# A change to a kernel

A Trainium2 kernel in Tile. Each change is traced through the code before it is run; then its result is given, and at the end why.

## The inputs

From the reference program:

~~~python
D_MODEL = 1024
BATCH = 1
SEQ = 512
DEPTH = 2
GRID_W = 64
CTX_LEN = 256
CONV_W = 1024
CONV_K = 3
N_HEADS = 8
N_KV_HEADS = 2
HEAD_DIM = 128
GROUP = N_HEADS // N_KV_HEADS
Q_BLOCK = 128
ROPE_THETA = 10000.0
ROPE_AXIS_DIM = HEAD_DIM // 2
ROPE_PAIRS = ROPE_AXIS_DIM // 2
ATTN_SCALE = HEAD_DIM ** -0.5
GLA_HEADS = 4
GLA_DK = D_MODEL // 2
GLA_DV = D_MODEL
GLA_DKH = GLA_DK // GLA_HEADS
GLA_DVH = GLA_DV // GLA_HEADS
GLA_RANK = 16
GLA_TAU = 16.0
GLA_CHUNK = 64
N_BRANCH = 3
EPS = 1e-6
IN_SPLITS = (CONV_W, CONV_W, CONV_W, CONV_W,
             N_HEADS * HEAD_DIM, N_KV_HEADS * HEAD_DIM, N_KV_HEADS * HEAD_DIM,
             N_HEADS * HEAD_DIM,
             GLA_DK, GLA_DK, GLA_DV, GLA_RANK, GLA_RANK, GLA_DV,
             N_BRANCH * D_MODEL)
IN_WIDTH = sum(IN_SPLITS)
kernel_name = "hybrid_conv_gqa_gla_prefix_dit"
_drawn_inputs = setup_inputs
def setup_inputs(seed: int = 0) -> dict:
    key = jax.random.key(seed)
    ks = jax.random.split(key, 24)
    n = jax.random.normal
    f32 = jnp.float32
    return {
        "x": n(ks[0], (BATCH, SEQ, D_MODEL), f32),
        "c": n(ks[1], (BATCH, D_MODEL), f32),
        "ctx": n(ks[2], (BATCH, CTX_LEN, D_MODEL), f32),
        "c_ctx": n(ks[3], (D_MODEL,), f32),
        "w_ada": n(ks[4], (DEPTH, D_MODEL, 3 * D_MODEL), f32) * D_MODEL ** -0.5,
        "b_ada": 0.02 * n(ks[5], (DEPTH, 3 * D_MODEL), f32),
        "g_pre": 1.0 + 0.02 * n(ks[6], (DEPTH, D_MODEL), f32),
        "g_post": 1.0 + 0.02 * n(ks[7], (DEPTH, D_MODEL), f32),
        "w_in": n(ks[8], (DEPTH, D_MODEL, IN_WIDTH), f32) * D_MODEL ** -0.5,
        "conv_w": n(ks[9], (DEPTH, CONV_K, CONV_W), f32) * CONV_K ** -0.5,
        "q_norm_g": 1.0 + 0.02 * n(ks[10], (DEPTH, HEAD_DIM), f32),
        "k_norm_g": 1.0 + 0.02 * n(ks[11], (DEPTH, HEAD_DIM), f32),
        "w_decay_fwd": n(ks[12], (DEPTH, GLA_RANK, GLA_DK), f32) * GLA_RANK ** -0.5,
        "b_decay_fwd": 0.01 * n(ks[13], (DEPTH, GLA_DK), f32),
        "w_decay_bwd": n(ks[14], (DEPTH, GLA_RANK, GLA_DK), f32) * GLA_RANK ** -0.5,
        "b_decay_bwd": 0.01 * n(ks[15], (DEPTH, GLA_DK), f32),
        "gla_norm_g": 1.0 + 0.02 * n(ks[16], (DEPTH, GLA_DVH), f32),
        "w_br_conv": n(ks[17], (DEPTH, CONV_W, D_MODEL), f32) * CONV_W ** -0.5,
        "w_br_attn": n(ks[18], (DEPTH, N_HEADS * HEAD_DIM, D_MODEL), f32) * (N_HEADS * HEAD_DIM) ** -0.5,
        "w_br_gla": n(ks[19], (DEPTH, GLA_DV, D_MODEL), f32) * GLA_DV ** -0.5,
        "b_gate": 0.02 * n(ks[20], (DEPTH, N_BRANCH * D_MODEL), f32),
        "w_out": n(ks[21], (DEPTH, D_MODEL, D_MODEL), f32) * D_MODEL ** -0.5,
    }
def setup_inputs(seed=0):
    import zlib
    import numpy as np
    out = dict(_drawn_inputs(seed))
    spreads = {}
    factors = {'g_post': 3.634,
     'q_norm_g': 8.0,
     'k_norm_g': 8.0,
     'b_decay_fwd': 8.0,
     'b_decay_bwd': 8.0,
     'gla_norm_g': 8.0,
     'b_gate': 8.0}
    for name, (base, spread) in spreads.items():
        noise = np.random.default_rng([zlib.crc32(name.encode()), seed]).standard_normal(out[name].shape)
        drawn = base * np.exp(spread * noise) if base else spread * noise
        out[name] = __import__('jax').numpy.asarray(drawn.astype(out[name].dtype))
    for name, factor in factors.items():
        out[name] = (out[name] * factor).astype(out[name].dtype)
    return out
~~~

## The kernel

This version passes the check below. Parts that the changes do not touch are left out, as marked.

~~~python
from contextlib import ExitStack
import numpy as np
import concourse.bass as bass
import concourse.tile as tile
from concourse import mybir
from concourse._compat import with_exitstack
F32 = mybir.dt.float32
F32R = mybir.dt.float32r
BF16 = mybir.dt.bfloat16
U8 = mybir.dt.uint8
AF = mybir.ActivationFunctionType
ALU = mybir.AluOpType
AX = mybir.AxisListType
P = 128
D = 1024
NK = D // P
NLAT, NCTX = 512, 256
NT = NLAT + NCTX
DEPTH = 2
HD = 128
DVH = 256
EPS = 1e-6
SCALE = HD ** -0.5
O_CB, O_CC, O_CX, O_CZ = 0, 1024, 2048, 3072
O_Q, O_K, O_V, O_ZA = 4096, 5120, 5376, 5632
O_GQ, O_GK, O_GV, O_RF, O_ZG, O_MG = 6656, 7168, 7680, 8704, 8736, 9760
V_PRE, V_ADA, V_GATE, V_CONV, V_DF, V_DB, V_GN, V_N = 0, 8, 24, 48, 72, 76, 80, 82
PARTS = ((0, 0), (0, 1), (1, 0))
# ... lines 29 to 35 stand in the diff
    "q_tr1": (1500, 1950), "values": (1000, 1000), "weights": (1500, 1500), "scores": (2000, 2500),
    "g_r": (1920, 2400), "g_q": (1500, 1500), "g_parts": (0, 0), "g_decays": (1000, 1000), "g_k": (1500, 1500),
    "g_decays2": (0, 300), "g_v": (1500, 1500), "g_v2": (1500, 1500), "g_diag": (1500, 1500), "g_lev0": (2500, 2500),
    "g_lev": (5500, 5500), "g_fin": (1500, 562), "g_ktr": (5000, 5000), "g_qfin": (0, 800), "g_st0": (3000, 3000),
    "g_st1": (1000, 500), "g_st2": (1000, 1600), "g_outtr": (1000, 1000), "g_scaled": (1000, 1000),
    "g_outs": (1500, 1500),
}
class Unit:
# ... lines 44 to 49 stand in the diff
def weave(main, side):
    total, want = sum(s.cost for s in main), sum(s.lat for s in side)
    scale = total / max(want, 1e-9)
    out, i, done, need = [], 0, 0.0, 0.0
    for s in side:
        need += s.lat * scale
        while i < len(main) and done + 1e-6 < need:
            done += main[i].cost
            out.append(main[i])
            i += 1
        out.append(s)
    return out + main[i:]
@with_exitstack
def trunk(ctx, tc, T, out):
    nc = tc.nc
    pool = ctx.enter_context(tc.tile_pool(name="pool", bufs=1))
    psum = ctx.enter_context(tc.tile_pool(name="psum", bufs=1, space=bass.MemoryType.PSUM))
    dram = ctx.enter_context(tc.tile_pool(name="dram", bufs=1, space=bass.MemoryType.DRAM))
    ctx.enter_context(tc.manual_schedule())
# ... lines 69 to 75 stand in the diff
        return pool.tile([P, 512], dt, tag="L", bufs=3, name=name)
    def small(shape, name, bufs=2, dt=F32):
        return pool.tile(list(shape), dt, tag=name, bufs=bufs, name=name)
    def psA():
        return psum.tile([P, 1024], F32, tag="A", bufs=3, name="psA")
    def psB():
        return psum.tile([P, 512], F32, tag="B", bufs=2, name="psB")
    mm, act, dve, pl = nc.tensor.matmul, nc.scalar, nc.vector, nc.gpsimd
    load = nc.sync.dma_start
    def tt(o, a, b, op, e=dve):
        e.tensor_tensor(out=o, in0=a, in1=b, op=op)
    def sub_parts(hi, lo, src):
        act.copy(out=hi, in_=src)
        tt(lo, src, hi.bitcast(F32), ALU.subtract)
# ... lines 90 to 95 left out
    def new_raw():
        return pool.tile([P, 1024], F32, tag="raw", bufs=RAW_BUFS, name="raw")
    def tr(o, i, n=P):
        nc.tensor.transpose(o, i, ident[:n, :n])
# ... lines 100 to 110 left out
    def exp_table():
        act.activation(out=small([P, 1], "tiny", bufs=1), in_=one, func=AF.Exp)
    def unit(w, cols, k0, nk, split=True):
        n = nk * sum(c[1] for c in cols)
        def start(u):
            u.raw = new_raw()
            rv = u.raw[:, :n].rearrange("p (k c) -> p k c", k=nk)
            at = 0
            for c0, cw in cols:
                load(out=rv[:, :, at:at + cw], in_=w[k0 * P:(k0 + nk) * P, c0:c0 + cw].rearrange("(k p) c -> p k c", p=P))
                at += cw
        return Unit(start, (lambda u: split_unit(u, n, nk)) if split else None)
    def split_unit(u, n, nk):
        hl = pool.tile([P, 2, 1024], F32R, tag="hl", bufs=HL_BUFS, name="hl")
        sub_parts(hl[:, 0, :n], hl[:, 1, :n], u.raw[:, :n])
        u.val = [hl[:, s, :n].rearrange("p (k c) -> p k c", k=nk) for s in range(2)]
    def unit_a(w, c0):
# ... lines 128 to 134 stand in the diff
            segs.append((NLAT, NCTX, (hTc[kb][:, 0, :], hTc[kb][:, 1, :])))
        return segs
    def h_block(kb, tb, s):
        return hTl[kb][:, s, tb * P:(tb + 1) * P] if tb < 4 else hTc[kb][:, s, (tb - 4) * P:(tb - 3) * P]
    def gemm_a(ps, w, src, ntok, kbs=range(NK)):
        for kb in kbs:
# ... lines 141 to 145 left out
    def gemm_b(ps, u2, tb, second=False):
        for kb in range(NK):
# ... lines 148 to 151 left out
    def col_steps(u, src, ntok, evac, before=None):
        st = {}
        c = (24 * (216 + (109 if ntok > NLAT else 0))) / 4
        def piece(i):
            if i == 0:
                st["ps"] = psA()
                if before:
                    before(st)
            gemm_a(st["ps"], u.val, src, ntok, range(2 * i, 2 * i + 2))
# ... lines 161 to 166 stand in the diff
            for r0, n, ap in (
                (V_PRE, 8, T["g_pre"][l].rearrange("(r p) -> r p", p=P)),
                (V_ADA, 16, T["b_ada"][l][:2 * D].rearrange("(r p) -> r p", p=P)),
                (V_GATE, 24, T["b_gate"][l].rearrange("(r p) -> r p", p=P)),
                (V_CONV, 24, T["conv_w"][l].rearrange("t (r p) -> (t r) p", p=P)),
# ... lines 172 to 180 left out
            v = pool.tile([P, V_N], F32, tag="vec", bufs=2, name="vec")
# ... lines 182 to 186 left out
    def ada_vectors(vec, a):
        vec["a"] = a
        vec["sh"] = pool.tile([P, 2, NK], F32, tag="sh", bufs=2, name="sh")
        vec["sc"] = pool.tile([P, 2, NK], F32, tag="sc", bufs=2, name="sc")
    def ada_unit(l, cols, kb):
        def go(u):
            raw = new_raw()
# ... lines 194 to 197 left out
    def ada_rows(l, cols, r0s):
        us = [ada_unit(l, cols, kb) for kb in range(NK)]
# ... lines 200 to 233 left out
        r0, c0 = 64 * (q // 2), 256 * (q % 2)
        us, st = [], {}
# ... lines 236 to 252 left out
                dve.tensor_copy(out=mod[r0:r0 + 64, c0:c0 + 256], in_=st["ps"][r0:r0 + 64, :256])
        return ([Step(lambda i=i: piece(i), [us[i]], 800.0) for i in range(3)],
                Step(lambda: to_columns(vec, 2 * q, 2, (r0,), c0, 64 if q < 2 else P)))
    def gate_rows(l):
        def fn():
# ... lines 258 to 267 left out
        mm(pb, lhsT=ident[:, row:row + 1].to_broadcast([P, P]), rhs=mod, start=True, stop=True)
        gb[t, j] = G(name="gb")[:, :512]
        act.copy(out=gb[t, j], in_=pb)
# ... lines 271 to 279 left out
    def make_h(kb, xns, t, vec, st):
        n = P * len(xns)
        if "dve" not in st and t == 0 and kb < 2:
            if kb == 0:
                st["A"] = psA()
            ps = st["A"][:, kb * 512:(kb + 1) * 512]
        else:
# ... lines 287 to 293 stand in the diff
            dve.tensor_scalar(out=hf, in0=ps[:, :n], scalar1=sc, scalar2=sh, op0=ALU.mult, op1=ALU.add)
        else:
            act.activation(out=hf, in_=ps[:, :n], func=AF.Identity, bias=sh, scale=sc)
        act.copy(out=ht[:, 0, :], in_=hf)
        st[t, kb] = (hf, ht)
    def make_h_low(kb, t, st):
# ... lines 300 to 306 stand in the diff
        tab = {}
        slack = lambda name: SLACK[name][l]
        def tables(key):
            Cg = G(name="C")
            C, g = Cg[:, :512].rearrange("p (b d) -> p b d", b=4), Cg[:, 512:512 + P]
            load(out=g, in_=T[key + "_norm_g"][l].partition_broadcast(P))
            Sn = G(name="S")[:, :512].rearrange("p (b d) -> p b d", b=4)
            load(out=C, in_=T["cos"].rearrange("(b p) d -> p b d", p=P))
            load(out=Sn, in_=T["sin"].rearrange("(b p) d -> p b d", p=P))
            tt(C, C, g.unsqueeze(1).to_broadcast([P, 4, P]), ALU.mult, pl)
            gv = g.rearrange("p (a h d) -> p a h d", a=2, h=2)
            for b in range(4):
                dv = Sn[:, b, :].rearrange("p (a h d) -> p a h d", a=2, h=2)
                for hh in range(2):
                    tt(dv[:, :, hh, :], dv[:, :, hh, :], gv[:, :, 1 - hh, :], ALU.mult, pl)
            tab[key] = (C, Sn, g)
        def rope_heads(st, key, nt, heads, first):
            C, Sn, g = tab[key]
            ms = mean_eps(st["ss"][:, :nt * heads], nt * heads, HD)
            st["r"] = rstd_of(ms, nt * heads)
        def rotate(st, key, nt, heads):
            C, Sn, g = tab[key]
            st["xh"] = []
            for j in range(heads):
# ... lines 331 to 337 left out
                xv, tv, sv = v4(xh[:, :512]), v4(t2[:, :512]), v4(Sn.rearrange("p b d -> p (b d)"))
# ... lines 339 to 363 left out
        def burst_out(st, n, heads, extra=None):
            ps, tbs = st["ps"][n]
# ... lines 366 to 373 left out
        for g in range(2):
            kv, K = {}, {}
            us = units_b(w, [(O_K + g * HD, HD), (O_V + g * HD, HD)])
            def take_v(ps, tbs, K=K):
# ... lines 378 to 380 left out
                src = ps[:, :n * 256].rearrange("p (b c) -> p b c", c=256)[:, :, P:]
                hi, lo = (t[:, tbs[0] * P:(tbs[0] + n) * P].rearrange("p (b c) -> p b c", c=P) for t in K["v"])
# ... lines 383 to 390 left out
            def k_tr(kv=kv, K=K):
                K["k"] = (G(F32R, name="kThi"), G(F32R, name="kTlo"))
                transposed(kv["xh"][0], 6, *K["k"])
            k_step = Step(k_tr, cost=650, lat=slack("k_tr"))
            for hp in range(2):
                h0 = g * 4 + hp * 2
# ... lines 397 to 404 stand in the diff
                S.append(Step(lambda us=uq, Q=Q: burst(us, Q, [0, 1, 2, 3], 2, True), uq, 10400, slack("q")))
                S.append(Step(lambda Q=Q: burst_out(Q, len(Q["ps"]) - 1, 2), lat=0))
                if hp == 0:
                    S.append(k_step)
                S.append(Step(lambda Q=Q, nt=nt: rope_heads(Q, "q", nt, 2, 0), lat=slack("q_rope")))
# ... lines 410 to 415 left out
                def scores(n, Q=Q, K=K):
                    j, tp = n["j"], n["tp"]
                    n["pe"] = []
                    for tb in (2 * tp, 2 * tp + 1):
                        ps = psA()
                        qs = slice(tb * P, (tb + 1) * P)
# ... lines 422 to 431 left out
                def weights(n):
                    tp = n["tp"]
                    blocks = range(6) if tp < 2 else range(4, 6)
# ... lines 435 to 476 left out
    later = []
    def gla(l, nq, u_dram, vec, sz):
        w = T["w_in"][l]
        slack = lambda name: SLACK[name][l]
        nqb = nq // P
        S = []
# ... lines 483 to 502 left out
        heads = []
# ... lines 504 to 541 left out
        for h in range(4):
# ... lines 543 to 647 left out
                            dve.scalar_tensor_tensor(out=new, in0=Hd["S"][d][c], scalar=Hd["tot"][:, d, c:c + 1],
                                                     in1=ps[:, o:o + 256], op0=ALU.mult, op1=ALU.add)
# ... lines 650 to 665 left out
            def scaled(cp, Hd=Hd):
                ps, r = Hd["o", cp]
                o = L(name="on")
                for i in range(2):
                    dve.tensor_scalar(out=o[:, i * 256:(i + 1) * 256], in0=ps[:, i * 256:(i + 1) * 256],
                                      scalar1=r[:, i:i + 1], scalar2=None, op0=ALU.mult)
                Hd["on", cp] = o
            def out_tr(cp, Hd=Hd, h=h):
# ... lines 674 to 683 left out
                U = o
# ... lines 685 to 687 left out
                later.append(lambda: load(
                    out=u_dram[2 * h * P:(2 * h + 2) * P, cp * 256:(cp + 1) * 256].rearrange("(j p) t -> p j t", p=P),
                    in_=U.rearrange("p (j t) -> p j t", j=2)))
            S.append(Step(lambda Hd=Hd: decay_parts(Hd), lat=slack("g_parts")))
            S += side_cols(unit_a(w, O_GQ + h * HD), nq, evac_q, slack("g_q"))
            S.append(Step(lambda h=h, Hd=Hd: decays(h, Hd), cost=700, lat=slack("g_decays")))
# ... lines 694 to 704 stand in the diff
            if h < 3:
                S.append(Step(lambda h=h: decay_weights(h + 1, Hds[h + 1]), lat=0))
            S.append(Step(lambda f=states: f(0, 2), cost=1730, lat=slack("g_st0")))
            S.append(Step(lambda f=states: f(2, 4), cost=1730, lat=slack("g_st1")))
            S.append(Step(lambda f=states: f(4, 5), cost=870, lat=slack("g_st2")))
            ncp = nqb // 2
            for i in range(ncp + 2):
                if i >= 2:
                    S.append(Step(lambda cp=i - 2, f=out_tr: f(cp), cost=450, lat=slack("g_outtr")))
                if 1 <= i <= ncp:
                    S.append(Step(lambda cp=i - 1, f=scaled: f(cp), lat=slack("g_scaled")))
                if i < ncp:
                    S.append(Step(lambda cp=i, f=outs: f(cp), cost=2600, lat=slack("g_outs")))
# ... lines 718 to 728 stand in the diff
            def evac_c(ps, st, c=c):
                c["u"] = H(name="u")
                act.copy(out=c["u"][:, :nq], in_=ps[:, :nq])
            def evac_x(ps, st, c=c, tap=tap):
                u = c["u"]
                tt(u[:, :nq], ps[:, :nq], u[:, :nq], ALU.mult)
                c["u0"] = u
            def taps(i, c=c, tap=tap):
                u = c["u0"]
                if i == 0:
                    c["cv"] = H(name="cv")
                    pl.tensor_scalar(out=c["cv"][:, :nq], in0=u[:, :nq], scalar1=tap(1), scalar2=None, op0=ALU.mult)
                cv = c["cv"]
                for a, b in segs[i - 2:i - 1] if i >= 2 else ():
                    for o, x, w_ in ((cv[:, a + 1:b], u[:, a:b - 1], tap(0)), (cv[:, a:b - 1], u[:, a + 1:b], tap(2))):
                        dve.scalar_tensor_tensor(out=o, in0=x, scalar=w_, in1=o, op0=ALU.mult, op1=ALU.add)
            def evac_z(ps, st, c=c):
# ... lines 746 to 757 stand in the diff
                    for i, s_ in enumerate(steps):
                        s_.fn = (lambda g=s_.fn, i=i, t_=taps: (g(), t_(i)))
# ... lines 760 to 765 stand in the diff
        hi, lo = where(F32R, name="hi"), where(F32R, name="lo")
        sub_parts(hi[:, :n], lo[:, :n], src)
        return hi, lo
    def gated_y(l, nq, off, u_dram, Y):
        S = []
        for kb in range(NK):
            def before(st, kb=kb):
                st["u"] = M(name="u")
                load(out=st["u"][:, :nq], in_=u_dram[kb * P:(kb + 1) * P, :nq])
            def evac(ps, st):
                sz = M(name="sz")
                act.activation(out=sz[:, :nq], in_=ps[:, :nq], func=AF.Silu)
                tt(sz[:, :nq], sz[:, :nq], st["u"][:, :nq], ALU.mult)
# ... lines 779 to 785 stand in the diff
                s.append((NLAT, NCTX, tuple(t[:, NLAT:NT] for t in Y[kb])))
            return s
        S = []
# ... lines 789 to 803 stand in the diff
                tt(sg[:, :nq], sg[:, :nq], ps[:, :nq], ALU.mult)
# ... lines 805 to 814 stand in the diff
        for kb in range(NK):
            def evac_z(ps, st, kb=kb):
                sz[kb] = H(name="sz")
                act.activation(out=sz[kb][:, :nq], in_=ps[:, :nq], func=AF.Silu)
            early += col_steps(unit_a(w, O_ZG + kb * P), src_h, nq, evac_z)
        for nb in range(NK):
            def evac_g(ps, st, nb=nb):
                sg[nb] = H(name="sg")
                act.activation(out=sg[nb][:, :nq], in_=ps[:, :nq], func=AF.Sigmoid,
# ... lines 824 to 834 stand in the diff
                s.append((NLAT, NCTX, tuple(t[:, NLAT:NT] for t in Y[kb])))
            return s
# ... lines 837 to 850 stand in the diff
        S = []
        o0, gb, fl = {}, {}, {}
        ps0 = {}
        u0 = [unit(w, [(0, 512)], 2 * i, 2) for i in range(4)]
        u1 = [unit(w, [(512, 512)], 2 * i, 2) for i in range(4)]
        def prep_wo(u):
# ... lines 857 to 863 stand in the diff
            u.prep, u.out = prep_wo, "wo"
        def first(i):
            if i == 0:
                for tb in order:
                    if len(ps0) % 2 == 0:
                        A = psA()
# ... lines 870 to 927 left out
        at = {(3, 1): (0, 4), (4, 0): (4, 8), (4, 1): (8, 12), (5, 0): (12, 16)}
# ... lines 929 to 943 left out
    prog = []
    x1_dram = dram.tile([NLAT, D], F32, name="x1")
    vecs = [{} for _ in range(DEPTH)]
    xn = {}
    def setup():
        rows = L(name="crow")[:40, :P]
# ... lines 950 to 954 left out
        load(out=ident, in_=T["ident"])
# ... lines 956 to 959 left out
        ps = psB()
        tr(ps[:, :40], rows, 40)
        dve.tensor_copy(out=cst[:, :, 0:2], in_=ps[:, :16].rearrange("p (t k) -> p k t", t=2))
        a = pool.tile([P, V_N], F32, tag="vec", bufs=2, name="avec")[:, :24]
# ... lines 964 to 978 left out
        xn[tb] = x0[tb][:2]
    def set_masks(l0, l1):
        n = (l1 - l0) * P
        raw = M(name="mraw")[:, :n]
        pl.dma_start(out=raw, in_=T["masks"][:, l0:l1, :].rearrange("p l t -> p (l t)"))
        pl.tensor_copy(out=masks[:, l0:l1, :].rearrange("p l t -> p (l t)"), in_=raw)
    def h_steps(t, kbs, vec, on_dve=False):
        tbs = (4, 5) if t else (0, 1, 2, 3)
        st, S = {"dve": 1} if on_dve else {}, []
        for kb in kbs:
# ... lines 989 to 994 stand in the diff
        a, b = steps[::2], steps[1::2]
        return a[:1] + [x for p in zip(a[1:], b) for x in p] + b[-1:]
    v0 = vecs[0]
    sv = small_vectors(0, v0, pl.dma_start)
    prog += [Step(setup, cost=3500.0)]
    tbs = (0, 1, 2, 3, 4, 5)
    prog += [Step(lambda tb=tb: load_x0(tb), cost=1460.0) for tb in tbs[:4]]
    quarters = [ada_quarter(q, v0) for q in range(4)]
    prog[-1].opens = list(quarters[0][0][0].units)
    def norm_steps(tbs):
        S = []
        for i in range(len(tbs) + 1):
            if i < len(tbs):
                S.append(Step(lambda tb=tbs[i]: norm_x0(tb)))
# ... lines 1009 to 1023 stand in the diff
        u_att = dram.tile([D, NT], F32, name=f"u_att{l}")
        u_gla = dram.tile([D, NT], F32, name=f"u_gla{l}")
# ... lines 1026 to 1039 stand in the diff
        else:
            hs = lagged(h_steps(0, range(NK), vec))
            prog += [att.pop(0)] + hs[:6] + [C[0]] + hs[6:8] + [X[0]] + hs[8:10] + [C[1]] + hs[10:12] + [X[1]] + hs[12:14] + [C[2]] + hs[14:] + [X[2], C[3], X[3]] + Z
# ... lines 1043 to 1063 stand in the diff
            prog += w_out(l, (0, 1, 2, 3), merged, xn, [])
    units, last_use, hold = [], {}, {}
    for i, s in enumerate(prog):
        if s.opens:
            for u in s.opens:
                hold[id(u)] = i + 1
        for u in s.units:
            if id(u) not in last_use:
                units.append(u)
            last_use[id(u)] = i
    n_load = n_prep = 0
    index = {id(u): n for n, u in enumerate(units)}
    def live(i, ring):
# ... lines 1077 to 1083 stand in the diff
    clock, settled, ends = 0.0, 0, []
    dma, arrival = 0.0, {}
    def advance(i, need):
        nonlocal n_load, n_prep, settled, dma
        moved = True
        while settled < i and ends[settled] + SETTLE_NS <= clock:
# ... lines 1090 to 1131 left out
    for lev in range(7):
        m = 1 << lev
        same = (i[:, None] // (2 * m)) == (i[None, :] // (2 * m))
# ... lines 1135 to 1146 left out
    arrays, T = {}, {}
# ... lines 1148 to 1151 left out
        T[name] = nc.dram_tensor(f"in_{name}", a.shape, mybir.dt.from_np(a.dtype), kind="ExternalInput").ap()
# ... lines 1153 to 1157 left out
~~~

## The check

Each version is built for the chip and then run in the instruction-level simulator with its race detector on. The run must end, and the outputs must be finite and agree with the reference within bounds. A version can fail by a data race, a semaphore race, a deadlock, NaN or inf, wrong values, a read of memory that it has not written, or a refusal by the build. The simulator fills memory that was never written with NaN and refuses most reads of bytes that still belong to an earlier tile. Tile gives a tile its slot at its first write; tiles of one tag take their slots in the order in which the code first writes them, while other ready work may be reordered; a deadlock over slots is found when the kernel is built. The race detector takes semaphore waits and drains, with what follows from them, as order. Queue order serves between TensorE's matmuls and transposes, except in the row-tile case below; on another engine it does not order a compute instruction's write after an earlier compute instruction's read, whatever the distance. It also counts as data races, when nothing orders them, two engines on one PSUM bank and 32-partition quadrant, reads included; two matmuls from different row tiles of one tiling mode into one bank and quadrant; and two Pool instructions in which different Q7 cores both read or both write the same 16 partitions, the cores being counted from each operand's start partition. A wait on an engine's compute instruction covers its earlier compute instructions. Most reads of SBUF or PSUM bytes last written under another tensor's name are refused, padding included.

## Change 1, to the kernel above

~~~diff
--- before.py
+++ after.py
@@ -29,7 +29,8 @@
 RAW_BUFS, HL_BUFS = 3, 4
 LOAD_NS = 3500.0
 SETTLE_NS = 2500.0
-AHEAD = {"raw": RAW_BUFS, "G": 8, "hl": HL_BUFS, "wo": 4}
+AHEAD = {"raw": RAW_BUFS, "G": 7, "hl": HL_BUFS, "wo": 4, "none": 99}
+HN, NQ = NT // 2, 3
 SLACK = {
     "kv_ctx": (2400, 1500), "kv": (1500, 1200), "k_rope": (1000, 2000), "k_rot": (2500, 2500), "k_tr": (4000, 4000),
     "q_ctx": (2400, 1500), "q": (1500, 1500), "q_rope": (2500, 2500), "q_rot": (2500, 2500), "q_tr0": (5000, 5000),
@@ -44,6 +45,7 @@
     def __init__(self, load, prep=None, ring="raw", out="hl", ns=1460.0):
         self.load, self.prep, self.ring, self.out, self.ns = load, prep, ring, out, ns
         self.raw = self.val = None
+        self.until = self
 class Step:
     def __init__(self, fn, units=(), cost=1.0, lat=0.0, opens=()):
         self.fn, self.units, self.cost, self.lat, self.opens = fn, list(units), cost, lat, opens
@@ -69,7 +71,7 @@
     def H(dt=F32, name="h"):
         return pool.tile([P, NT], dt, tag="H", bufs=16, name=name)
     def G(dt=F32, name="g"):
-        return pool.tile([P, NT], dt, tag="G", bufs=16, name=name)
+        return pool.tile([P, NT], dt, tag="G", bufs=14, name=name)
     def M(dt=F32, name="m"):
         return pool.tile([P, NT], dt, tag="M", bufs=2, name=name)
     def L(dt=F32, name="l"):
@@ -128,7 +130,18 @@
         return unit(w, [(c0, P)], 0, NK)
     def units_b(w, cols):
         return [unit(w, cols, 0, 4), unit(w, cols, 4, 4)]
-    hTl, hTc = {}, {}
+    def new_h():
+        return pool.tile([P, 2 * NT], F32R, tag="hT", bufs=NK, name="hT")
+    hTl, hTc, hTa = {}, {}, {}
+    h_base = {}
+    def h_views(kb, l):
+        b = h_base[kb]
+        if l == 0:
+            hTa[kb] = b.rearrange("p (s n) -> p s n", s=2)
+            hTl[kb], hTc[kb] = hTa[kb][:, :, :NLAT], hTa[kb][:, :, NLAT:]
+        else:
+            hTl[kb] = b[:, :2 * NLAT].rearrange("p (s n) -> p s n", s=2)
+            hTc[kb] = b[:, 2 * NLAT:].rearrange("p (s n) -> p s n", s=2)
     def src_h(kb, ntok):
         segs = [(0, NLAT, (hTl[kb][:, 0, :], hTl[kb][:, 1, :]))]
         if ntok > NLAT:
@@ -161,6 +174,92 @@
             if i == 3:
                 evac(st["ps"], st)
         return [Step(lambda i=i: piece(i), [u], c) for i in range(4)]
+    TX = [{}, {}, {}, {}, {}]
+    def pair_units(wa, ca, wb, cb):
+        raws, val = [], {}
+        def start(u, w, c0):
+            u.raw = new_raw()
+            load(out=u.raw.rearrange("p (k c) -> p k c", k=NK), in_=w[:, c0:c0 + P].rearrange("(k p) c -> p k c", p=P))
+            raws.append(u.raw)
+        def blocks(raw, k):
+            return raw[:, :NQ * 256].rearrange("p (q two c) -> p q two c", q=NQ, two=2)[:, :, k, :]
+        def split(n, raw):
+            hl = pool.tile([P, 2, 1024], F32R, tag="hl", bufs=HL_BUFS, name="hl")
+            sub_parts(hl[:, 0, :n], hl[:, 1, :n], raw[:, :n])
+            return lambda kb: [hl[:, s, kb * P:(kb + 1) * P] for s in range(2)]
+        def prep_a(u):
+            val["p"] = split(NQ * 256, raws[0])
+        def prep_s(u):
+            a, b = raws
+            s1 = pool.tile([P, 2, NQ * P], F32R, tag="s1", bufs=2, name="s1")
+            f = s1[:, 1, :].bitcast(F32)
+            v = f.rearrange("p (q c) -> p q c", q=NQ)
+            tt(v, blocks(b, 0), blocks(b, 1), ALU.add, pl)
+            tt(blocks(b, 0), blocks(a, 0), blocks(b, 0), ALU.subtract, pl)
+            tt(blocks(a, 0), v, blocks(a, 0), ALU.subtract, pl)
+            tt(blocks(a, 1), blocks(a, 1), blocks(a, 0), ALU.subtract, pl)
+            sub_parts(s1[:, 0, :], s1[:, 1, :], f)
+            val["a"] = split(1024, a)
+            val["s1"] = lambda q: [s1[:, s, q * P:(q + 1) * P] for s in range(2)]
+        def prep_d(u):
+            val["d"] = split(1024, raws[1])
+        ua = Unit(lambda u: start(u, wa, ca), prep_a)
+        us = Unit(lambda u: start(u, wb, cb), prep_s)
+        ud = Unit(lambda u: None, prep_d, ring="none", ns=0.0)
+        ua.until, us.until = us, ud
+        return [ua, us, ud], val
+    def pair_steps(wa, ca, wb, cb, evac):
+        us, val = pair_units(wa, ca, wb, cb)
+        st = {}
+        qs, rest = range(NQ), range(2 * NQ, NK)
+        half = lambda kb, t: [hTa[kb][:, s, t * HN:(t + 1) * HN] for s in range(2)]
+        x = lambda i: [TX[i][q] for q in qs]
+        def run(ps, ws, xs, start=True, stop=True):
+            n = len(ws)
+            for j in range(n):
+                for z, (a, b) in enumerate(PARTS):
+                    mm(ps, lhsT=ws[j][a], rhs=xs[j][b], start=(start and j == 0 and z == 0), stop=(stop and j == n - 1 and z == 2),
+                       skip_group_check=True)
+        def plain(ps, name, t, start=False):
+            if len(rest):
+                run(ps, [val[name](kb) for kb in rest], [half(kb, t) for kb in rest], start=start)
+        def p1():
+            A = psA()
+            st["U"], st["V"] = A[:, :HN], A[:, 512:512 + HN]
+            st["ab"], st["cd"] = M(name="ab"), M(name="cd")
+            st["c"] = H(name="c")
+            run(st["U"], [val["p"](2 * q) for q in qs], [half(2 * q, 0) for q in qs])
+            act.copy(out=st["ab"][:, :HN], in_=st["U"])
+        def p2():
+            run(st["V"], [val["p"](2 * q + 1) for q in qs], [half(2 * q + 1, 0) for q in qs])
+        def p6():
+            run(st["U"], [val["a"](2 * q) for q in qs], x(2), start=False)
+            act.copy(out=st["ab"][:, HN:], in_=st["U"])
+        def r11():
+            plain(st["V"], "a", 0)
+            tt(st["c"][:, :HN], st["V"], st["ab"][:, :HN], ALU.add)
+        def p7():
+            run(st["U"], [val["d"](2 * q) for q in qs], x(3), start=False)
+            act.copy(out=st["cd"][:, :HN], in_=st["U"])
+        def p5():
+            run(st["V"], [val["s1"](q) for q in qs], x(1))
+            act.copy(out=st["cd"][:, HN:], in_=st["V"])
+            tt(st["ab"][:, HN:], st["ab"][:, HN:], st["cd"][:, HN:], ALU.add, pl)
+        def p3():
+            W = psB()[:, :HN]
+            run(W, [val["a"](2 * q + 1) for q in qs], [half(2 * q + 1, 1) for q in qs])
+            plain(W, "a", 1)
+            tt(st["c"][:, HN:], W, st["ab"][:, HN:], ALU.add)
+        def r22():
+            plain(st["V"], "d", 1)
+            tt(st["cd"][:, HN:], st["V"], st["cd"][:, :HN], ALU.add)
+        def p4():
+            run(st["U"], [val["d"](2 * q + 1) for q in qs], x(4), start=False)
+            plain(st["U"], "d", 0)
+            evac(st["c"], st["cd"][:, HN:], st["U"])
+        a, b = 9 * 173.0, 6 * 173.0
+        return [Step(p1, us[:1], a), Step(p2, us[:1], a), Step(p6, us[1:2], a), Step(r11, us[1:2], b), Step(p7, us[2:], a),
+                Step(p5, us[1:2], a), Step(p3, us[1:2], a + b), Step(r22, us[2:], b), Step(p4, us[2:], a + b)]
     def small_vectors(l, vec, start=None):
         def fn():
             rows = L(name="rows")[:V_N, :P]
@@ -287,7 +386,8 @@
             ps = psB()
         for i, xn in enumerate(xns):
             tr(ps[:, i * P:(i + 1) * P], xn[kb // 4][:, (kb % 4) * P:(kb % 4 + 1) * P])
-        ht = pool.tile([P, 2, n], F32R, tag="hTl" if t == 0 else "hTc", bufs=NK, name="hT")
+        h_views(kb, 1)
+        ht = (hTc if t else hTl)[kb]
         hf = M(name="hf")[:, :n]
         sc, sh = vec["sc"][:, t, kb:kb + 1], vec["sh"][:, t, kb:kb + 1]
         if t == 0 and (kb % 2 == 0 or "dve" in st):
@@ -300,7 +400,6 @@
         hf, ht = st[t, kb]
         tt(ht[:, 1, :], hf, ht[:, 0, :].bitcast(F32), ALU.subtract,
            dve if t == 0 and (kb % 2 == 0 or "dve" in st) else pl)
-        (hTl if t == 0 else hTc)[kb] = ht
     def attention(l, nq, u_dram):
         w = T["w_in"][l]
         S = []
@@ -397,8 +496,7 @@
                 uq = units_b(w, [(O_Q + h0 * HD, 2 * HD)])
                 Q = {}
                 nt = nq // P
-                if hp == 0:
-                    S.append(Step(lambda: tables("q"), lat=0))
+                S.append(Step(lambda: tables("q"), lat=0))
                 if nt > 4:
                     S.append(Step(lambda us=uq, Q=Q: burst(us, Q, [4, 5], 2, False), uq, 5200, slack("q_ctx")))
                     S.append(Step(lambda Q=Q: burst_out(Q, 0, 2), lat=0))
@@ -694,11 +792,15 @@
             S += side_cols(unit_a(w, O_GK + h * HD), NT, evac_k, slack("g_k"))
             S.append(Step(lambda Hd=Hd: decays2(Hd), lat=slack("g_decays2")))
             uv = units_b(w, [(O_GV + h * DVH, DVH)])
-            S.append(Step(lambda uv=uv, f=v_burst: f(uv, [4, 5], False), uv, 5200, slack("g_v")))
-            S.append(Step(lambda uv=uv, f=v_burst: f(uv, [0, 1, 2, 3], True), uv, 10400, slack("g_v2")))
             S.append(Step(diagonal, cost=1000, lat=slack("g_diag")))
             for lev in range(7):
                 S.append(Step(lambda lev=lev, f=level: f(lev), cost=1000, lat=slack("g_lev0" if lev == 0 else "g_lev")))
+                if lev == 4:
+                    S.append(Step(lambda uv=uv, f=v_burst: f(uv, [4, 5], False), uv, 5200, slack("g_v")))
+                if lev == 5:
+                    S.append(Step(lambda uv=uv, f=v_burst: f(uv, [0, 1, 2, 3], True), uv, 10400, slack("g_v2")))
+            if h == 3:
+                S[-1].last_h = True
             S.append(Step(finals, lat=slack("g_fin")))
             S.append(Step(key_tr, cost=1300, lat=slack("g_ktr")))
             S.append(Step(q_finals, lat=slack("g_qfin")))
@@ -718,11 +820,11 @@
             heads.append(S)
             S = []
         return heads
-    def conv_y(l, nq, vec, Y):
+    def conv_y(l, nq, vec, sink, kbs=range(NK)):
         w = T["w_in"][l]
         segs = [(0, NLAT)] + ([(NLAT, NT)] if nq > NLAT else [])
         S = []
-        for kb in range(NK):
+        for kb in kbs:
             c = {}
             def tap(t, kb=kb):
                 return vec["v"][:, V_CONV + t * 8 + kb:V_CONV + t * 8 + kb + 1]
@@ -746,12 +848,12 @@
                 sz = c["u"] = M(name="sz")
                 act.activation(out=sz[:, :nq], in_=ps[:, :nq], func=AF.Silu)
                 exp_table()
-            def evac_b(ps, st, c=c):
+            def evac_b(ps, st, c=c, kb=kb):
                 cv = c["cv"]
                 tt(cv[:, :nq], cv[:, :nq], ps[:, :nq], ALU.mult)
                 y = c["u"]
                 tt(y[:, :nq], cv[:, :nq], y[:, :nq], ALU.mult)
-                Y.append(split_to(y[:, :nq], nq))
+                sink(kb, y)
             for o, f in ((O_CC, evac_c), (O_CX, evac_x), (O_CZ, evac_z), (O_CB, evac_b)):
                 steps = col_steps(unit_a(w, o + kb * P), src_h, nq, f)
                 if o == O_CZ and kb > 0:
@@ -760,6 +862,74 @@
                 elif o == O_CZ:
                     steps[3].fn = (lambda g=steps[3].fn, t_=taps: (g(), [t_(i) for i in range(4)]))
                 S += steps
+        return S
+    def first_projections(vec, y_d, sg_d, z_d):
+        w = T["w_in"][0]
+        store = lambda dst, src: later.append(lambda: load(out=dst, in_=src))
+        rows = lambda kb: slice(kb * P, (kb + 1) * P)
+        def conv_pairs(kb):
+            c = {}
+            def tap(t):
+                return vec["v"][:, V_CONV + t * 8 + kb:V_CONV + t * 8 + kb + 1]
+            def evac_cx(u, d, ps):
+                tt(u[:, :HN], ps, u[:, :HN], ALU.mult)
+                tt(u[:, HN:], d, u[:, HN:], ALU.mult)
+                c["u"] = u
+            def taps(i):
+                u = c["u"]
+                if i == 0:
+                    c["cv"] = H(name="cv")
+                    pl.tensor_scalar(out=c["cv"], in0=u, scalar1=tap(1), scalar2=None, op0=ALU.mult)
+                cv = c["cv"]
+                for a, b in ((0, NLAT), (NLAT, NT))[i - 2:i - 1] if i >= 2 else ():
+                    for o, x, w_ in ((cv[:, a + 1:b], u[:, a:b - 1], tap(0)), (cv[:, a:b - 1], u[:, a + 1:b], tap(2))):
+                        dve.scalar_tensor_tensor(out=o, in0=x, scalar=w_, in1=o, op0=ALU.mult, op1=ALU.add)
+            def evac_zb(z, d, ps):
+                cv = c["cv"]
+                act.activation(out=z, in_=z, func=AF.Silu)
+                exp_table()
+                tt(cv[:, :HN], ps, cv[:, :HN], ALU.mult)
+                tt(cv[:, HN:], d, cv[:, HN:], ALU.mult)
+                tt(cv, cv, z, ALU.mult)
+                store(y_d[rows(kb), :], cv)
+            zb = pair_steps(w, O_CZ + kb * P, w, O_CB + kb * P, evac_zb)
+            for i in range(4):
+                zb[i].fn = (lambda g=zb[i].fn, i=i: (g(), taps(i)))
+            return pair_steps(w, O_CC + kb * P, w, O_CX + kb * P, evac_cx) + zb
+        def act_pairs(off, dst, func, bias_at=None):
+            S = []
+            for kb in range(0, NK, 2):
+                def evac(c, d, ps, kb=kb):
+                    e = H(name="e2")
+                    bias = (lambda k: {}) if bias_at is None else (
+                        lambda k: {"bias": vec["v"][:, bias_at + k:bias_at + k + 1]})
+                    act.activation(out=e[:, :HN], in_=ps, func=func, **bias(kb + 1))
+                    act.activation(out=e[:, HN:], in_=d, func=func, **bias(kb + 1))
+                    act.activation(out=c, in_=c, func=func, **bias(kb))
+                    exp_table()
+                    store(dst[rows(kb), :], c)
+                    store(dst[rows(kb + 1), :], e)
+                S += pair_steps(w, off + kb * P, w, off + (kb + 1) * P, evac)
+            return S
+        conv = sum((conv_pairs(kb) for kb in range(1, NK)), [])
+        gates = [act_pairs(O_MG + b * D, sg_d[b], AF.Sigmoid, V_GATE + 8 * b) for b in range(3)]
+        return conv, gates, [act_pairs(o, z, AF.Silu) for o, z in zip((O_ZA, O_ZG), z_d)]
+    def load_y(srcs, Y, spread):
+        t = {}
+        def get(kb):
+            tiles = [M(name="u") for _ in srcs]
+            for x, src in zip(tiles, srcs):
+                load(out=x, in_=src[kb * P:(kb + 1) * P, :])
+            if len(srcs) > 1:
+                tt(tiles[0], tiles[0], tiles[1], ALU.mult)
+            return tiles[0]
+        split = lambda kb: Y.append(split_to(t.pop(kb), NT))
+        S = []
+        for kb in range(NK + 1):
+            if kb < NK:
+                S.append(Step(lambda kb=kb: t.__setitem__(kb, get(kb)), cost=spread))
+            if kb > 0:
+                S.append(Step(lambda kb=kb - 1: split(kb), cost=spread))
         return S
     def split_to(src, n, where=None):
         where = where or H
@@ -779,7 +949,7 @@
                 Y.append(split_to(sz[:, :nq], nq))
             S += col_steps(unit_a(T["w_in"][l], off + kb * P), src_h, nq, evac, before)
         return S
-    def branch(l, nq, br, wname, Y, vec, mg_dram):
+    def branch(l, nq, br, wname, Y, vec, mg_dram, sg_d=None):
         def src_y(kb, ntok):
             s = [(0, NLAT, tuple(t[:, :NLAT] for t in Y[kb]))]
             if ntok > NLAT:
@@ -789,15 +959,19 @@
         for nb in range(NK):
             c = {}
             rows = slice(nb * P, (nb + 1) * P)
+            tile_of = M if sg_d is None else G
             def evac_g(ps, st, c=c, nb=nb):
                 c["sg"] = M(name="sg")
                 act.activation(out=c["sg"][:, :nq], in_=ps[:, :nq], func=AF.Sigmoid,
                                bias=vec["v"][:, V_GATE + br * 8 + nb:V_GATE + br * 8 + nb + 1])
                 if br == 0:
                     exp_table()
-            def before(st, c=c, rows=rows):
+            def before(st, c=c, rows=rows, tile_of=tile_of):
+                if sg_d is not None:
+                    c["sg"] = M(name="sg")
+                    load(out=c["sg"], in_=sg_d[rows, :])
                 if br > 0:
-                    st["m"] = M(name="m")
+                    st["m"] = tile_of(name="m")
                     load(out=st["m"][:, :nq], in_=mg_dram[br - 1][rows, :nq])
             def evac_y(ps, st, c=c, rows=rows):
                 sg = c["sg"]
@@ -805,10 +979,11 @@
                 if br > 0:
                     tt(sg[:, :nq], sg[:, :nq], st["m"][:, :nq], ALU.add)
                 later.append(lambda: load(out=mg_dram[br][rows, :nq], in_=sg[:, :nq]))
-            S += col_steps(unit_a(T["w_in"][l], O_MG + br * D + nb * P), src_h, nq, evac_g)
+            if sg_d is None:
+                S += col_steps(unit_a(T["w_in"][l], O_MG + br * D + nb * P), src_h, nq, evac_g)
             S += col_steps(unit_a(T[wname][l], nb * P), src_y, nq, evac_y, before)
         return S
-    def branch_c(l, nq, u_dram, vec, mg_dram, merged, sz):
+    def branch_c(l, nq, u_dram, vec, mg_dram, merged, sz, sg_d=None, z_d=None):
         w = T["w_in"][l]
         sg, Y = {}, {}
         early, gating, rest = [], [], []
@@ -824,11 +999,18 @@
                                bias=vec["v"][:, V_GATE + 16 + nb:V_GATE + 17 + nb])
             early += col_steps(unit_a(w, O_MG + 2 * D + nb * P), src_h, nq, evac_g)
         def gate(kb):
-            u = M(name="u")
+            u = (M if z_d is None else G)(name="u")
             load(out=u[:, :nq], in_=u_dram[kb * P:(kb + 1) * P, :nq])
+            if z_d is not None:
+                load_sz(kb)
             tt(sz[kb][:, :nq], sz[kb][:, :nq], u[:, :nq], ALU.mult)
+        def load_sz(kb):
+            sz[kb] = G(name="sz")
+            load(out=sz[kb], in_=z_d[kb * P:(kb + 1) * P, :])
         def parts(kb):
-            Y[kb] = split_to(sz[kb][:, :nq], nq, G)
+            v = new_h().rearrange("p (s n) -> p s n", s=2)
+            Y[kb] = v[:, 0, :], v[:, 1, :]
+            sub_parts(v[:, 0, :nq], v[:, 1, :nq], sz[kb][:, :nq])
         def src_y(kb, ntok):
             s = [(0, NLAT, tuple(t[:, :NLAT] for t in Y[kb]))]
             if ntok > NLAT:
@@ -837,14 +1019,19 @@
         gating = [[Step(lambda kb=kb: gate(kb)), Step(lambda kb=kb: parts(kb))] for kb in range(NK)]
         for nb in range(NK):
             def before(st, nb=nb):
-                st["m"] = M(name="m")
+                st["m"] = (M if z_d is None else G)(name="m")
                 pl.dma_start(out=st["m"][:, :nq], in_=mg_dram[1][nb * P:(nb + 1) * P, :nq])
+                if sg_d is not None:
+                    sg[nb] = G(name="sg")
+                    load(out=sg[nb], in_=sg_d[nb * P:(nb + 1) * P, :])
             def evac_y(ps, st, nb=nb):
                 t = sg[nb]
                 tt(t[:, :nq], t[:, :nq], ps[:, :nq], ALU.mult)
                 tt(st["m"][:, :nq], t[:, :nq], st["m"][:, :nq], ALU.add)
                 merged.append(split_to(st["m"][:, :nq], nq))
             rest += col_steps(unit_a(T["w_br_gla"][l], nb * P), src_y, nq, evac_y, before)
+        if z_d is not None:
+            early = [Step(lambda kb=kb: load_sz(kb)) for kb in (6, 7)]
         return early, gating, rest
     def w_out(l, order, merged, xn, h_ctx):
         w = T["w_out"][l]
@@ -857,7 +1044,8 @@
             rv = u.raw.rearrange("p (k c) -> p k c", k=2)
             u.val = []
             for k in range(2):
-                t = pool.tile([P, 2, 512], F32R, tag="hTl", bufs=NK, name="wo")
+                b = h_base[2 * u1.index(u) + k] = new_h()
+                t = b[:, :1024].rearrange("p (s n) -> p s n", s=2)
                 sub_parts(t[:, 0, :], t[:, 1, :], rv[:, k, :])
                 u.val.append(t)
         for u in u1:
@@ -989,6 +1177,48 @@
             S.append(Step(lambda kb=kb: make_h(kb, [xn[tb] for tb in tbs], t, vec, st)))
             S.append(Step(lambda kb=kb: make_h_low(kb, t, st)))
         return S
+    def raw_h(kb):
+        h_base[kb] = new_h()
+        h_views(kb, 0)
+        ps = psA()
+        for tb in range(6):
+            tr(ps[:, tb * P:(tb + 1) * P], xn[tb][kb // 4][:, (kb % 4) * P:(kb % 4 + 1) * P])
+        f = hTa[kb][:, 1, :].bitcast(F32)
+        if kb % 2:
+            act.copy(out=f, in_=ps[:, :NT])
+        else:
+            dve.tensor_copy(out=f, in_=ps[:, :NT])
+    def first_h(q, vec):
+        f = {}
+        def scaled():
+            for kb in (2 * q, 2 * q + 1):
+                f[kb] = hTa[kb][:, 1, :].bitcast(F32)
+                for t, c in ((0, slice(0, NLAT)), (1, slice(NLAT, NT))):
+                    sc, sh = vec["sc"][:, t, kb:kb + 1], vec["sh"][:, t, kb:kb + 1]
+                    dve.tensor_scalar(out=f[kb][:, c], in0=f[kb][:, c], scalar1=sc, scalar2=sh, op0=ALU.mult, op1=ALU.add)
+                act.copy(out=hTa[kb][:, 0, :], in_=f[kb])
+        def sums():
+            if q >= NQ:
+                return
+            g, h = f[2 * q], f[2 * q + 1]
+            for i in (1, 3, 2, 4):
+                TX[i][q] = H(F32R, name="tx").rearrange("p (s n) -> p s n", s=2)
+            x = lambda i: TX[i][q][:, 1, :].bitcast(F32)
+            lo, up = slice(0, HN), slice(HN, NT)
+            tt(x(1), g[:, up], g[:, lo], ALU.subtract)
+            tt(x(3), h[:, up], g[:, up], ALU.subtract)
+            tt(x(2), h[:, up], x(1), ALU.subtract)
+            tt(x(4), h[:, lo], x(2), ALU.subtract)
+        def low():
+            for kb in (2 * q, 2 * q + 1):
+                tt(hTa[kb][:, 1, :], f[kb], hTa[kb][:, 0, :].bitcast(F32), ALU.subtract)
+        def parts():
+            for i in (2, 1, 3, 4):
+                if q < NQ:
+                    v = TX[i][q]
+                    sub_parts(v[:, 0, :], v[:, 1, :], v[:, 1, :].bitcast(F32))
+                    TX[i][q] = [v[:, 0, :], v[:, 1, :]]
+        return [Step(scaled), Step(sums), Step(low), Step(parts)]
     def zipped(*lists):
         return [s for group in zip(*lists) for s in group]
     def lagged(steps):
@@ -1009,15 +1239,11 @@
             if i > 0:
                 S.append(Step(lambda tb=tbs[i - 1]: scale_x0(tb)))
         return S
-    prog += norm_steps(tbs[:4])
     ctx_loads = [Step(lambda tb=tb: load_x0(tb), cost=1460.0) for tb in tbs[4:]]
+    prog += ctx_loads
     quarters[0][0][0].cost = 5000.0
-    prog += ctx_loads
-    pair = lambda q: [h_steps(t, [2 * q + i], v0, t == 0) for t, i in (((0, 0), (0, 1), (1, 0), (1, 1)) if q == 0 else
-                                                                       ((0, 0), (1, 0), (0, 1), (1, 1)))]
-    h0 = [lagged(sum(pair(q), [])) for q in range(4)]
-    ctx_norm = norm_steps(tbs[4:])
-    prog += quarters[0][0] + ctx_norm[:2] + [quarters[0][1]] + h0[0][:2] + ctx_norm[2:] + h0[0][2:] + sv[:1]
+    prog += norm_steps(tbs) + [Step(lambda kb=kb: raw_h(kb)) for kb in range(NK)] + sv[:1]
+    h0 = [first_h(q, v0) for q in range(4)]
     for l in range(DEPTH):
         nq = NT if l == 0 else NLAT
         vec = vecs[l]
@@ -1026,14 +1252,18 @@
         mg_dram = [dram.tile([D, NT], F32, name=f"mg{l}_{b}") for b in range(2)]
         merged = []
         Ya, Yb = [], []
-        conv = conv_y(l, nq, vec, Ya)
+        keep = lambda kb, y, Ya=Ya, nq=nq: Ya.append(split_to(y[:, :nq], nq))
+        y_d = [dram.tile([D, NT], F32, name=f"sp{i}") for i in range(6)] if l == 0 else None
+        if l == 0:
+            keep = lambda kb, y, dst=y_d[0]: later.append(lambda: load(out=dst[:P, :], in_=y))
+        conv = conv_y(l, nq, vec, keep, range(1) if l == 0 else range(NK))
         att = attention(l, nq, u_att)
         C, X, Z = conv[:4], conv[4:8], conv[8:12]
         if l == 0:
-            (q1, f1), (q2, f2), (q3, f3) = quarters[1:]
+            (q0, f0), (q1, f1), (q2, f2), (q3, f3) = quarters
             split = lambda u: Step(lambda: None, u[0].units)
-            prog.insert(prog.index(h0[0][3]), split(C))
             ctx_loads[-1].opens = C[0].units
+            prog += q0 + [f0] + h0[0][:1] + [split(C)] + h0[0][1:]
             prog += [C[0], split(X)] + q1 + [X[0], split(Z), f1] + h0[1] + [Z[0], C[1]] + q2 + [X[1], f2] + h0[2] + [Z[1], C[2]]
             prog += q3 + [X[2], f3] + h0[3] + [sv[1], Z[2], C[3], X[3], Z[3]]
             prog += [Step(lambda: set_masks(0, 4)), Step(lambda: set_masks(4, 7))]
@@ -1043,21 +1273,38 @@
         conv = conv[12:]
         sz = {}
         heads = gla(l, nq, u_gla, vec, sz)
-        early, gating, rest = branch_c(l, nq, u_gla, vec, mg_dram, merged, sz)
         mods_next = []
         if l < DEPTH - 1:
             nv = vecs[l + 1]
             mods_next += small_vectors(l + 1, nv) + ada_half(l + 1, 0, nv) + ada_half(l + 1, 1, nv)
         mods_next += gate_rows(l)
-        prog += weave(conv + branch(l, nq, 0, "w_br_conv", Ya, vec, mg_dram), att + (heads[0] if l else []))
-        main = weave(gated_y(l, nq, O_ZA, u_att, Yb) + branch(l, nq, 1, "w_br_attn", Yb, vec, mg_dram) + early[:32], mods_next)
-        late = early[32:]
-        for kb in range(6):
-            late.insert(4 + 5 * kb, gating[kb][0])
-        late.insert(len(late) - 2, gating[0][1])
-        prog += weave(main + late, sum(heads[1 if l else 0:], []))
-        prog += [gating[kb][1] for kb in range(1, 4)] + [rest[0], rest[4]] + [gating[4][1], gating[5][1]]
-        prog += [rest[1], rest[5], gating[6][1], gating[7][1], rest[2], rest[6], rest[3], rest[7]] + rest[8:]
+        if l == 0:
+            pairs, gates, paths = first_projections(vec, y_d[0], y_d[1:4], y_d[4:])
+            early, gating, rest = branch_c(l, nq, u_gla, vec, mg_dram, merged, sz, y_d[3], y_d[5])
+            main = weave(gates[0] + paths[0] + gates[1] + paths[1] + gates[2] + load_y([y_d[0]], Ya, 500.0) +
+                         branch(l, nq, 0, "w_br_conv", Ya, vec, mg_dram, y_d[1]), mods_next)
+            last = branch(l, nq, 1, "w_br_attn", Yb, vec, mg_dram, y_d[2])
+            for kb in range(6):
+                last.insert(len(last) - 11 + 2 * kb, gating[kb][0])
+            main = conv + pairs + main + load_y([u_att, y_d[4]], Yb, 500.0) + last
+            for s in main:
+                s.cost = max(s.cost, 1.0)
+            side = att + sum(heads, [])
+            side.insert(len(side) - 12, early[0])
+            side.insert(len(side) - 12, early[1])
+            prog += weave(main, side)
+            prog += [gating[kb][1] for kb in range(8)] + [rest[0], rest[4], rest[1], rest[5], rest[2], rest[6], rest[3], rest[7]] + rest[8:]
+        else:
+            early, gating, rest = branch_c(l, nq, u_gla, vec, mg_dram, merged, sz)
+            prog += weave(conv + branch(l, nq, 0, "w_br_conv", Ya, vec, mg_dram), att + heads[0])
+            main = weave(gated_y(l, nq, O_ZA, u_att, Yb) + branch(l, nq, 1, "w_br_attn", Yb, vec, mg_dram) + early[:32], mods_next)
+            late = early[32:]
+            for kb in range(6):
+                late.insert(4 + 5 * kb, gating[kb][0])
+            late.insert(len(late) - 2, gating[0][1])
+            prog += weave(main + late, sum(heads[1:], []))
+            prog += [gating[kb][1] for kb in range(1, 4)] + [rest[0], rest[4]] + [gating[4][1], gating[5][1]]
+            prog += [rest[1], rest[5], gating[6][1], gating[7][1], rest[2], rest[6], rest[3], rest[7]] + rest[8:]
         if l < DEPTH - 1:
             prog += w_out(l, (4, 5, 0, 1, 2, 3), merged, xn, h_steps(1, range(NK), nv))
         else:
@@ -1077,7 +1324,7 @@
         n = 0
         for k, u in enumerate(units[:n_load]):
             if u.ring == ring:
-                n += (k >= n_prep) if u.prep else (last_use[id(u)] >= i)
+                n += (index[id(u.until)] >= n_prep) if u.prep else (last_use[id(u)] >= i)
             if u.prep and u.out == ring and k < n_prep:
                 n += last_use[id(u)] >= i
         return n
~~~

### Trace

1. The hunks in order:
   - Constants: `AHEAD` G 7, ring "none", `HN` = 384, `NQ` = 3. `Unit.until` is added.
   - Tag G goes from 16 to 14 slots.
   - Tag `hT` (8 tiles of 1536 words) replaces `hTl`/`hTc`; `h_base` and `h_views` are added.
   - `pair_units`/`pair_steps`: tags raw, hl, s1, M, H, one psA, one psB.
   - `make_h` writes through views. `tables("q")` now runs for each `hp`. `v_burst` moves behind levels 4 and 5.
   - `conv_y` takes a sink. `first_projections` and `load_y` are new.
   - `branch` and `branch_c` read `sg` and `z` from DRAM. Y of `branch_c` moves from G to hT.
   - The `wo` tiles come from `new_h`. `raw_h` and `first_h` replace the first layer's `h_steps`.
   - The program assembly and `live` change.

2. Space. Before, `hTl` took 8·4096 B and `hTc` 8·2048 B, 49152 B together. Now `hT` takes 8·6144 = 49152 B. G loses 2·3072 = 6144 B, and `s1` adds 2·(2·384·4) = 6144 B. The net change is zero bytes.

3. Do the seven products give the right blocks?
   - `prep_s` makes S1 = b0+b1, then b0 := a0−b0 (S3), a0 := S1−a0 (S2), a1 := a1−a0 (S4).
   - `sums` makes x1 = g_up−g_lo, x3 = h_up−g_up, x2 = h_up−x1, x4 = h_lo−x2.
   - U holds P1, then P1+P6, then +P7. V holds P2 plus the rest, giving c_lo with P1.
   - c_up = P3 + rest + (P1+P6) + P5. d_up = P5 + rest + (P1+P6+P7). U + a22·x4 + rest gives d_lo, where x4 is the negated Winograd term, so the plus sign is right.
   - Blocks 6 and 7 stay plain in both raws. The algebra holds.

4. PSUM flags. U is in bank 0 (columns 0 to 383) and V in bank 1 (512 to 895). `p1` starts U once; `p6`, `p7` and `p4` use `start=False`. The Trainium skill's PSUM page says a matmul without `first_mm` adds where the bit is set, and that ScalarE and VectorE accesses leave the bits alone, so the sums persist across `act.copy`. `p5` restarts V only after `r11` has read it, and Tile orders that bank access. Correct.

5. Raw and hl rings. `ua.until = us` and `us.until = ud` keep raw a until `prep_s` and raw b until `prep_d`; `live` counts them by `index[id(u.until)] >= n_prep`. `prep_a` copies raw a before `prep_s` overwrites it, a tracked hazard. At the worst side burst, hl holds us, ud and two burst units: 4 of 4. Two `s1` slots cover us and us'. These counts fit.

6. hT reuse by `wo`. Could `prep_wo` be issued while `branch_c`'s Y still fills all 8 slots? Preps go in order, and `u0[3]` needs a fourth hl slot. While the last `rest` unit is live, that unit and `u0[0..2]` fill it. The `u1` preps therefore come after the last reads of Y. `make_h` later writes into `h_base[kb]` itself, over `wo` columns already read.

7. hT reuse in layer 1. `gating[0][1]` stands before the last two pieces of `late`, which read blocks 4 to 7; block 0 of h was read in piece 0. The side work left there is behind `v_burst`, so the slot of block 0 can be released.

8. First layer. `raw_h` fills 768 of 1024 columns and copies them to `hTa[kb][:, 1, :]`. `scaled`, `sums`, `low`, `parts` run in that order, so `sums` sees f before `low` overwrites it. TX tiles are created 1, 3, 2, 4, and written in that order. `C[0]` follows `h0[0]`. No unwritten read is seen. TX takes 12 of 16 H slots, leaving 4 for c, cv and e2.

9. Tag M has `bufs=2`. `pair_steps` holds `ab` until `p3` and `cd` until `p4`, so both slots are taken while attention steps are woven in. Previously one M tile was held beside attention. Whether attention writes an M tile is in left-out lines; this stays open.

10. `load_y([u_att, y_d[4]], Yb, 500.0)` has two sources. The steps come out as get(0), get(1), split(0), get(2), split(1), and so on. By hand:
    - get(0): `tiles` = two M tiles. Tile 0a takes slot A and tile 0b slot B. `tt(tiles[0], tiles[0], tiles[1], ALU.mult)` runs, and B becomes free. 0a is returned and kept in `t[0]`.
    - get(1): 1a takes B. 1b needs A, which 0a still holds; the last reader of 0a is `split_to(t.pop(0), NT)` in split(0).
    - get(1) then issues the DVE multiply of 1a by 1b, which needs the load of 1b.
    - split(0) comes next: `act.copy` of 0a, then the DVE subtract reading 0a.

11. Does anything break that chain? The load of 1b waits for A. A waits for the DVE subtract of split(0). That subtract stands behind get(1)'s DVE multiply, which waits for the load of 1b. `tc.manual_schedule()` and the hand-made `prog` order point to instructions being kept as written, and VectorE's queue is strict FIFO, as the Trainium skill's TensorE page gives it. `weave` inserts side steps but keeps main's order, so split(0) cannot move before get(1). The cycle closes. Only a scheduler that hoists the ready subtract would avoid it.

12. Does the single-source call share this? `load_y([y_d[0]], Ya, 500.0)`: 0a in A, 1a in B, split(0) frees A, get(2) takes A. Two slots are enough. The old lagged `make_h` with `hf` has the same depth of two. Only the two-source form needs three.

13. Remaining places. `branch` with `sg_d` uses one M (`sg`) and G for `m`; `gate` and `load_sz` use G. DRAM spills go through `later` and are read much later under the same tensors. Layer 1's `mg_dram` path is unchanged. No further fault is visible.

14. Weighing: the algebra, the PSUM flags and the hT sharing hold. The fault that follows from printed lines is the M tag: a third tile is wanted while two slots exist, and its release lies behind its consumer on VectorE. Step 9's open point would end the same way. The forecast is a slot deadlock found at the build, with some room for a scheduler that moves the ready subtract ahead.

Verdict before the run: it deadlocks (chance of passing: 23 in 100).

### Result

The version deadlocked.

~~~text
DeadlockException: Deadlock detected!
Tile u_10803 (needed by I-10805, InstDMACopy from kernel.py::922) is waiting for a slot of tag 'M' of pool 'pool' (bufs=2); all of that tag's slots are held by u_10797, u_10802.
If the tiles on a line above must be live at the same time, raise bufs= for their tag or give some of them another tag.
  line 1401, in kernel: with tile.TileContext(nc) as tc:
~~~

## Trying a fix

Steps 10 and 11 found this fault. The message's u_10803, loaded at line 922, fits the second source of get(1); u_10797 and u_10802 fit the first tiles of get(0) and get(1), the two M slots. The two-source call needs split(0) before get(1); the one-source call does not.

~~~diff
--- before.py
+++ after.py
@@ -926,9 +926,10 @@
         split = lambda kb: Y.append(split_to(t.pop(kb), NT))
         S = []
-        for kb in range(NK + 1):
+        lag = 1 if len(srcs) == 1 else 0
+        for kb in range(NK + lag):
             if kb < NK:
                 S.append(Step(lambda kb=kb: t.__setitem__(kb, get(kb)), cost=spread))
-            if kb > 0:
-                S.append(Step(lambda kb=kb - 1: split(kb), cost=spread))
+            if kb >= lag:
+                S.append(Step(lambda kb=kb - lag: split(kb), cost=spread))
         return S
     def split_to(src, n, where=None):
~~~

With two sources, each product is now split before the next pair is loaded, so at most two M tiles are live and every release stands earlier in the order. Space, step count and costs stay as they were. A side step that keeps an M tile across a get would still close a cycle, and the 14 G slots may be too few beside eight sz tiles near the last head. The named cycle is gone; those later places leave moderate doubt. Chance of passing: 77 in 100.

The patched version was refused by the build.

~~~text
DOES NOT COMPILE: [INTERNAL_ERROR] [NCC_INLA001] Unhandled exception with message: === BIR verification failed ===
Reason: Instruction output is consumed by FP32r matmult I-380 but is not rounded to FP32r
Instruction: I-241
Opcode: TensorCopy
Instruction Source: (TensorCopy: I-241)Source Kernel "kernel:"File "kernel.py",line 1191
Output index: 0
Argument AP:
Access Pattern: [[1536,128],[1,768]]
Offset: 768
Memory Location: {hT_233}@SB<0,134208>(128x6144)#Internal DebugInfo: <hT_233||[128, 1536]>
[cut]
~~~

### A second try, on top of the first

The build now gets past the slots, so the first fault is gone and one that it hid shows. Instruction I-241 is the TensorCopy at line 1191, `dve.tensor_copy(out=f, in_=ps[:, :NT])` in `raw_h`. Its output, 768 words at offset 768 of `hT_233`, is the `[:, 1, :]` half through `.bitcast(F32)`. FP32r matmult I-380 reads that tile. `low` rewrites the half as F32R first, but the refusal names I-241, so the verifier likely ignores the overwrite. The rest is cut. The change started keeping F32 work in F32R tiles; `scaled`, the `sums` into `TX` and `prep_s` into `s1` repeat it. Rounding these writes would lose the low parts, so F32 tiles must hold them: H for f, M for the sums. `prep_s` can work inside the raws, since S3 = b1 - S2.

~~~diff
--- before.py
+++ after.py
@@ -193,11 +193,10 @@
             a, b = raws
             s1 = pool.tile([P, 2, NQ * P], F32R, tag="s1", bufs=2, name="s1")
-            f = s1[:, 1, :].bitcast(F32)
-            v = f.rearrange("p (q c) -> p q c", q=NQ)
-            tt(v, blocks(b, 0), blocks(b, 1), ALU.add, pl)
-            tt(blocks(b, 0), blocks(a, 0), blocks(b, 0), ALU.subtract, pl)
-            tt(blocks(a, 0), v, blocks(a, 0), ALU.subtract, pl)
+            s1h, s1l = (s1[:, s, :].rearrange("p (q c) -> p q c", q=NQ) for s in range(2))
+            tt(blocks(b, 0), blocks(b, 0), blocks(b, 1), ALU.add, pl)
+            sub_parts(s1h, s1l, blocks(b, 0))
+            tt(blocks(a, 0), blocks(b, 0), blocks(a, 0), ALU.subtract, pl)
+            tt(blocks(b, 0), blocks(b, 1), blocks(a, 0), ALU.subtract, pl)
             tt(blocks(a, 1), blocks(a, 1), blocks(a, 0), ALU.subtract, pl)
-            sub_parts(s1[:, 0, :], s1[:, 1, :], f)
             val["a"] = split(1024, a)
             val["s1"] = lambda q: [s1[:, s, q * P:(q + 1) * P] for s in range(2)]
@@ -1179,4 +1178,5 @@
             S.append(Step(lambda kb=kb: make_h_low(kb, t, st)))
         return S
+    raw_f = {}
     def raw_h(kb):
         h_base[kb] = new_h()
@@ -1185,5 +1185,5 @@
         for tb in range(6):
             tr(ps[:, tb * P:(tb + 1) * P], xn[tb][kb // 4][:, (kb % 4) * P:(kb % 4 + 1) * P])
-        f = hTa[kb][:, 1, :].bitcast(F32)
+        f = raw_f[kb] = H(name="hraw")
         if kb % 2:
             act.copy(out=f, in_=ps[:, :NT])
@@ -1191,8 +1191,8 @@
             dve.tensor_copy(out=f, in_=ps[:, :NT])
     def first_h(q, vec):
-        f = {}
+        f, xs = {}, {}
         def scaled():
             for kb in (2 * q, 2 * q + 1):
-                f[kb] = hTa[kb][:, 1, :].bitcast(F32)
+                f[kb] = raw_f.pop(kb)
                 for t, c in ((0, slice(0, NLAT)), (1, slice(NLAT, NT))):
                     sc, sh = vec["sc"][:, t, kb:kb + 1], vec["sh"][:, t, kb:kb + 1]
@@ -1203,7 +1203,8 @@
                 return
             g, h = f[2 * q], f[2 * q + 1]
-            for i in (1, 3, 2, 4):
-                TX[i][q] = H(F32R, name="tx").rearrange("p (s n) -> p s n", s=2)
-            x = lambda i: TX[i][q][:, 1, :].bitcast(F32)
+            m13, m24 = M(name="x13"), M(name="x24")
+            xs[1], xs[3] = m13[:, :HN], m13[:, HN:]
+            xs[2], xs[4] = m24[:, :HN], m24[:, HN:]
+            x = lambda i: xs[i]
             lo, up = slice(0, HN), slice(HN, NT)
             tt(x(1), g[:, up], g[:, lo], ALU.subtract)
@@ -1217,6 +1218,6 @@
             for i in (2, 1, 3, 4):
                 if q < NQ:
-                    v = TX[i][q]
-                    sub_parts(v[:, 0, :], v[:, 1, :], v[:, 1, :].bitcast(F32))
+                    v = H(F32R, name="tx").rearrange("p (s n) -> p s n", s=2)
+                    sub_parts(v[:, 0, :], v[:, 1, :], xs[i])
                     TX[i][q] = [v[:, 0, :], v[:, 1, :]]
         return [Step(scaled), Step(sums), Step(low), Step(parts)]
~~~

All printed F32 writes into F32R tiles of the change are gone, and no tag grows. H holds eight raw blocks at first, and raw blocks and TX together peak at 14 of 16, since `parts` creates TX after `low` has released two. The two M tiles live only from `sums` to `parts`, as deep as the old `hf` pair. The risks are H slots held by left-out startup code and a further refusal behind this one; the algebra is unchanged apart from rounding. Chance of passing: 70 in 100.

The patched version passed the check.

The run confirms that both faults are gone; the patched version was not run on a chip. The patch cures them. It gives up placing a two-source load before the previous split in the order, and the in-place F32 work in `hT`, `TX` and `s1`. The build named only `raw_h`'s copy, so the `TX` and `prep_s` hunks are not proven singly. That the verifier ignores the overwrite stays a reading. As `low` rewrites the half in F32R before the products read it, no run shows that the refused program would have computed wrong values; what is shown is that the build does not accept it.

## Why change 1 failed

The rule for the first fault is the message's own: a tile waits while all slots of its tag are held. `tc.manual_schedule()` evidently keeps the printed order. Before the change, `gated_y` split its product within the same `evac`, which protected it.

The second rule is the build's, as its message puts it for this TensorCopy: an instruction of this kind whose output an FP32r matmult consumes has to write it rounded to FP32r. Before the change, `make_h` kept the unrounded values in `hf`, an F32 tile of tag M.

On a chip. The build stops while the instructions are being ordered, so no program exists and nothing reaches a chip.

The trace in hindsight. Steps 10 and 11 decided the deadlock: get(1) before split(0), counted against two M slots. Step 11's reservation about a scheduler that moves the ready subtract ahead is settled: it did not happen. Step 9's doubt is settled for this check: the patched version passed with `pair_steps` unchanged in its use of M.

The trace missed the second fault. Step 8 followed `raw_h`'s copy into `hTa[kb][:, 1, :]` and checked the order of the reads, but not the dtype in which a tile read by FP32r matmuls was written. Step 3 checked the algebra of `prep_s` and `sums`, not the dtype of their scratch. Step 13's "No further fault is visible" was therefore too wide.

Step 5's worst case for the hl ring and step 6's block on `u0[3]` rest partly on left-out ordering code; no run contradicted them. Step 8's four H slots beside TX stood in the passing run: the patched version creates each TX tile only in `parts`, but once the third `parts` has run all twelve are live there too.

To carry over. When a loader that keeps one tile for the next step is given a second source on the same tag, count the live tiles at the second trip, with the previous trip's kept tile not yet consumed, and find whether its release is written before or after the new load. When scratch work moves into a tile that FP32r matmuls read, check the dtype of every write to it, overwritten ones included.
